# A change to a kernel

A Trainium2 kernel in Tile for eight cores. Each change is traced through the code before it is run; then its result is given, and at the end why.

## The inputs

From the reference program:

~~~python
D_MODEL = 1024
BATCH = 1
SEQ = 512
DEPTH = 1
HEAD_DIM = 64
DIFF_HEADS = 4
DIFF_QK = 2 * HEAD_DIM
DIFF_V = 2 * HEAD_DIM
DIFF_WIDTH = DIFF_HEADS * DIFF_V
SWA_Q_HEADS = 8
SWA_KV_HEADS = 2
SWA_GROUP = SWA_Q_HEADS // SWA_KV_HEADS
SWA_WIDTH = SWA_Q_HEADS * HEAD_DIM
WINDOW = 128
BLOCK = 128
MIX_WIDTH = DIFF_WIDTH + SWA_WIDTH
N_ATT_HEADS = SWA_Q_HEADS + DIFF_HEADS
COL_DQ = DIFF_HEADS * DIFF_QK
COL_DK = DIFF_HEADS * DIFF_QK
COL_DV = DIFF_HEADS * DIFF_V
COL_SQ = SWA_Q_HEADS * HEAD_DIM
COL_SK = SWA_KV_HEADS * HEAD_DIM
COL_SV = SWA_KV_HEADS * HEAD_DIM
IN_WIDTH = COL_DQ + COL_DK + COL_DV + COL_SQ + COL_SK + COL_SV
SPLITS = (COL_DQ, COL_DQ + COL_DK, COL_DQ + COL_DK + COL_DV, COL_DQ + COL_DK + COL_DV + COL_SQ, COL_DQ + COL_DK + COL_DV + COL_SQ + COL_SK)
PEER_HEADS = 8
N_KEYS = 128
N_EXPERTS = N_KEYS * N_KEYS
PEER_QUERY = 256
PEER_HALF = PEER_QUERY // 2
PEER_TOPK = 16
PEER_CHUNK = 128
LN_EPS = 1e-5
DEEPNORM_ALPHA = (2 * DEPTH) ** 0.25
def setup_float32(seed: int = 0) -> dict:
    key = jax.random.key(0)
    ks = jax.random.split(key, 20)
    f32 = jnp.float32
    def nrm(k, shape, s):
        return jax.random.normal(k, shape, f32) * s
    col = jnp.arange(IN_WIDTH)
    is_v = ((col >= SPLITS[1]) & (col < SPLITS[2])) | (col >= SPLITS[4])
    col_scale = jnp.where(is_v, DEEPNORM_BETA, 1.0).astype(f32)
    L, D = DEPTH, D_MODEL
    return {
        "x": nrm(ks[0], (BATCH, SEQ, D), 1.0),
        "c": nrm(ks[1], (BATCH, D), 1.0),
        "w_ada": nrm(ks[2], (L, D, 6 * D), D ** -0.5),
        "b_ada": nrm(ks[3], (L, 6 * D), 0.01),
        "w_in": nrm(ks[4], (L, D, IN_WIDTH), D ** -0.5) * col_scale,
        "lambda_q1": nrm(ks[5], (L, HEAD_DIM), 0.1),
        "lambda_k1": nrm(ks[6], (L, HEAD_DIM), 0.1),
        "lambda_q2": nrm(ks[7], (L, HEAD_DIM), 0.1),
        "lambda_k2": nrm(ks[8], (L, HEAD_DIM), 0.1),
        "subln_g": 1.0 + nrm(ks[9], (L, DIFF_V), 0.02),
        "sinks": nrm(ks[10], (L, SWA_Q_HEADS), 0.5),
        "w_out": nrm(ks[11], (L, MIX_WIDTH, D), MIX_WIDTH ** -0.5 * DEEPNORM_BETA),
        "ln1_g": 1.0 + nrm(ks[12], (L, D), 0.02),
        "ln1_b": nrm(ks[13], (L, D), 0.02),
        "w_pq": nrm(ks[14], (L, D, PEER_HEADS * PEER_QUERY), D ** -0.5),
        "sub_keys": nrm(ks[15], (L, PEER_HEADS, 2, N_KEYS, PEER_HALF), PEER_HALF ** -0.5),
        "u_tab": nrm(ks[16], (L, N_EXPERTS, D), D ** -0.5 * DEEPNORM_BETA),
        "v_tab": nrm(ks[17], (L, N_EXPERTS, D), DEEPNORM_BETA),
        "ln2_g": 1.0 + nrm(ks[18], (L, D), 0.02),
        "ln2_b": nrm(ks[19], (L, D), 0.02),
    }
def setup_float32(seed=0):
    import zlib
    import numpy as np
    out = dict(_drawn_inputs(seed))
    spreads = {}
    factors = {'b_ada': 4.283,
     'lambda_q1': 8.0,
     'lambda_k1': 3.389,
     'lambda_q2': 4.881,
     'lambda_k2': 6.329,
     'subln_g': 7.271,
     'sinks': 5.878,
     'ln2_g': 2.909,
     'ln2_b': 2.842}
    for name, (base, spread) in spreads.items():
        noise = np.random.default_rng([zlib.crc32(name.encode()), seed]).standard_normal(out[name].shape)
        drawn = base * np.exp(spread * noise) if base else spread * noise
        out[name] = __import__('jax').numpy.asarray(drawn.astype(out[name].dtype))
    for name, factor in factors.items():
        out[name] = (out[name] * factor).astype(out[name].dtype)
    return out
def setup_inputs():
    return {k: jnp.asarray(v).astype(jnp.bfloat16) for k, v in setup_float32(0).items()}
~~~

## The kernel

This version passes the check below. Parts that the changes do not touch are left out, as marked.

~~~python
import numpy as np
import concourse.bass as bass
from concourse import mybir
F32 = mybir.dt.float32
BF16 = mybir.dt.bfloat16
I32 = mybir.dt.int32
AF = mybir.ActivationFunctionType
ALU = mybir.AluOpType
AX = mybir.AxisListType
ALL = [list(range(8))]
ALPHA = 2.0 ** 0.25
EPS = 1e-5
LAMBDA_INIT = 0.2
NEG = -1e30
Q = 4
# ... lines 16 to 23 left out
class Plan:
    def __init__(self):
        self.ops = {}
        self.free = {"a": [0.0] * 4, "b": [0.0] * 4}
        self.eng = {}
        self.done = {}
        self.where = {}
        self.table = None
    def op(self, key, eng, fn=None, need=(), dur=0.1, at=0.0, take=None, give=None, prio=None, table=None):
        assert key not in self.ops, key
        if not isinstance(eng, dict):
            eng = {eng: dur}
        self.ops[key] = dict(key=key, eng=eng, fn=fn, need=list(need), at=at, take=take or {}, give=give or {}, prio=prio, table=table)
    def _rank(self):
# ... lines 38 to 43 left out
        def visit(k):
            if k not in rank:
                o = self.ops[k]
                rank[k] = min(o["eng"].values()) + 0.15 + max((visit(u) for u in users[k]), default=0.0)
            return rank[k]
        for k in list(self.ops):
            visit(k)
        for k, o in self.ops.items():
            o["rank"] = rank[k] + (o["prio"] or 0.0)
    def _start(self, o, e):
        t = max(o["at"], self.eng.get(e, 0.0) if e != "X" else 0.0)
        for n in o["need"]:
            t = max(t, self.done[n] + (0.08 if self.where[n] == e else 0.16))
        for tag, c in o["take"].items():
            if len(self.free[tag]) < c:
                return None
# ... lines 60 to 66 stand in the diff
            for k, o in left.items():
                if any(n not in self.done for n in o["need"]):
                    continue
                for e, d in o["eng"].items():
                    t = self._start(o, e)
                    if t is not None:
                        if o["table"] and o["table"] != self.table and e == "A":
                            d += 1.3
                        best.append((t, e, d, o))
            assert best, ("stuck", list(left))
            if until and all(k in optional for k in left) and min(b[0] for b in best) > self.done[until]:
                break
            clear = [b for b in best if b[3]["key"] not in guard["fill"] or not any(
                k in left and b[0] - 0.3 < t < b[0] + b[2] - 0.1 for k, (t, e) in guard["times"].items() if e == b[1])]
            best = clear or best
            t0 = min(b[0] for b in best)
            near = [b for b in best if b[0] <= t0 + 0.25]
            t, e, d, o = max(near, key=lambda b: (b[3]["rank"], -(b[0] + b[2])))
            k = o["key"]
            del left[k]
            end = t + d
            if e != "X":
                self.eng[e] = end
            if o["table"] and e == "A":
                self.table = o["table"]
            for tag, c in o["take"].items():
                self.free[tag] = sorted(self.free[tag])[c:]
            for tag, c in o["give"].items():
                self.free[tag] += [end + 0.1] * c
            self.done[k], self.where[k] = end, e
# ... lines 97 to 110 stand in the diff
    V, A, P, T, S = nc.vector, nc.scalar, nc.gpsimd, nc.tensor, nc.sync
    x, c, w_ada, b_ada, w_in = (ins[k] for k in ("x", "c", "w_ada", "b_ada", "w_in"))
    pid = S.partition_id()
# ... lines 114 to 116 left out
    def bc(ap, axis, n):
        a = ap.unsqueeze(axis)
        shape = list(a.shape)
        shape[axis] = n
        return a.to_broadcast(shape)
    def dep(inst, on, why):
        tc.add_manual_dep(inst.ins, on.ins.name, mybir.DependencyInfo(mybir.DependencyClass.Sync, mybir.DependencyReason.DATA), reason=why)
    def copy(e, out, in_):
        {"V": V.tensor_copy, "A": A.copy, "P": P.tensor_copy}[e](out, in_)
# ... lines 126 to 131 left out
    ):
# ... lines 133 to 136 left out
        G = {}
        def ps(shape, dt=F32, tag="a"):
            return psum.tile(shape, dt, tag=tag, name="ps_" + tag)
        def ps2(shape, dt=F32):
            return ps(shape, dt, tag="b")
# ... lines 142 to 153 left out
        hg = keep.tile([128, 2, 8, 4, 64], BF16, name="hg")
# ... lines 155 to 160 left out
        rowsc = early.tile([4, 128], BF16, name="rowsc")
        x_sb = early.tile([128, 4, 1024], BF16, name="x_sb")
# ... lines 163 to 165 left out
        slp = early.tile([128, 2], F32, name="slp")
        snk16 = keep.tile([128, 1], BF16, name="snk16")
        lqk = early.tile([128, 4, 64], BF16, name="lqk")
        rows = early.tile([33, 128], BF16, name="rows")
        wa2 = early.tile([128, 8, 512], BF16, name="wa2")
# ... lines 171 to 173 left out
        wo = early.tile([128, 8, 1024], BF16, name="wo")
        u_nat = [tables.tile([128, 1024], BF16, name="table", tag="table") for _ in range(16)]
        def wcol(off, n):
            return w_in[0, :, bass.ds(off, n)].rearrange("(k p) n -> p k n", p=128)
        half = pid // 2
        quar = pid // 4
        A.preload_act_table_set("natural_log_exp_and_others")
        A.dma_start(out=x_sb[:, 0:2, :], in_=x[0, 0:256, :].rearrange("(t p) d -> p t d", p=128))
        S.dma_start(out=c_sb[:], in_=c[0, :].rearrange("(p k) -> p k", k=8))
        S.dma_start(out=wa1[:], in_=w_ada[0, :, bass.ds(pid * 256, 256)].rearrange("(p k) n -> p k n", k=8))
        S.dma_start(out=rowsb[:], in_=b_ada[0, bass.ds(pid * 256, 256)].rearrange("(a b) -> a b", b=128))
        S.dma_start(out=wq[:, :, 0:64], in_=wcol(pid * 64, 64))
# ... lines 186 to 220 stand in the diff
        onesm = keep.tile([128, 128], BF16, name="onesm")
        V.memset(onesm[:], 1.0 / 1024)
        onesb = keep.tile([128, 128], BF16, name="onesb")
        V.memset(onesb[:], 1.0)
        epst = keep.tile([128, 1], F32, name="epst")
        V.memset(epst[:], EPS)
        dist = early.tile([128, 512], F32, name="dist")
        P.iota(dist[:], pattern=[[-1, 512]], base=384, channel_multiplier=1, allow_small_or_imprecise_dtypes=True)
        sel = keep.tile([128, 16], BF16, name="sel")
        V.tensor_reduce(out=sel[:], in_=ident[:].rearrange("p (r s) -> p s r", s=16), axis=AX.X, op=ALU.add)
        biasD = early.tile([128, 512], F32, name="biasD")
        biasS = early.tile([128, 256], F32, name="biasS")
        code = keep.tile([128, 2, 128], I32, name="code")
        slot = keep.tile([128, 100], I32, name="slot")
# ... lines 235 to 246 left out
        pl = Plan()
# ... lines 248 to 253 left out
        sc1p = keep.tile([128, 8], F32, name="sc1p")
        m1 = every1[:].rearrange("p r f -> p (r f)")
        m2 = every2[:].rearrange("p r f -> p (r f)")
        def xtr(h, g):
            G["xt", h, g] = tp = ps2([128, 1024], BF16)
            for t in range(2):
                for k in range(4):
                    T.transpose(tp[:, k * 256 + t * 128:k * 256 + (t + 1) * 128], x_sb[:, 2 * h + t, (4 * g + k) * 128:(4 * g + k + 1) * 128], ident[:])
        def xev(h, g, e):
            copy(e, xT[:, 4 * g:4 * g + 4, 256 * h:256 * h + 256], G["xt", h, g][:].rearrange("p (k t) -> p k t", k=4))
        def warm(n):
            junk = ps([128, 512])
            for j in range(n):
# ... lines 267 to 273 stand in the diff
            for f in range(nf):
                for k in range(8):
                    T.matmul(mp[:, f:f + 1], w[:, k, f * 128:(f + 1) * 128], cs[:, k:k + 1], start=(k == 0), stop=(k == 7))
        def mod_send(nf, boff, nm, every):
            mine = keep.tile([128, nf], F32, name="modm" + nm)
            m = V.tensor_tensor(mine[:], G["mv" + nm][:, 0:nf], prmb[:, boff:boff + nf], op=ALU.add)
            if nm == "1":
                dep(x_late, m, "let the modulation pass first")
            G["mine" + nm] = mine
        def brow():
            G["rp"] = rp = ps2([128, 1024], BF16)
            T.transpose(rp[:, 0:2], rowsb[:], ident[0:2, 0:2])
        op("rp", "T", brow, at=14.6, dur=0.1, take={"b": 1}, prio=20, need=["mv1"])
        op("prmb", "V", lambda: V.tensor_copy(prmb[:, 0:2], G["rp"][:, 0:2]), need=["rp"], dur=0.07, give={"b": 1})
# ... lines 288 to 301 stand in the diff
        op("bSs", "P", bias_s, need=["bS"], dur=0.7)
        op("wvd", "P", lambda: P.tensor_copy(wv[:, :, 192:256], wv[:, :, 128:192]), at=21.4, dur=0.55, prio=10)
        op("iotaJ", "P", lambda: P.iota(iotaJ[:], pattern=[[1, 128], [0, 16]], base=0, channel_multiplier=0, allow_small_or_imprecise_dtypes=True), dur=2.4, at=26.0)
        q1 = early.tile([128, 512], BF16, name="q1")
        k1 = early.tile([128, 512], BF16, name="k1")
        vv = early.tile([128, 4, 256], BF16, name="vv")
        def hmod(e, k, h):
            c0 = slice(256 * h, 256 * h + 256)
            if e == "V":
                V.tensor_scalar(hT[:, k, c0], xT[:, k, c0], sc1p[:, k:k + 1], m1[:, k:k + 1], op0=ALU.mult, op1=ALU.add)
            else:
                A.activation(hT[:, k, c0], xT[:, k, c0], AF.Identity, scale=sc1p[:, k:k + 1], bias=m1[:, k:k + 1])
        def qk(k, h):
            c0 = slice(256 * h, 256 * h + 256)
            if k == 0:
                G["qp", h], G["kp", h] = ps([128, 256]), ps([128, 256])
            T.matmul(G["qp", h][:], wq[:, k, :], hT[:, k, c0], start=(k == 0), stop=(k == 7))
# ... lines 319 to 328 stand in the diff
                T.matmul(vp[:], hT[:, k, t * 128:(t + 1) * 128], wv[:, k, :], start=(k == 0), stop=(k == 7))
        for t in range(4):
            op(f"vp{t}", "T", lambda t=t: vproj(t), need=["wvd", f"qk{t // 2}7"], dur=1.0, take={"a": 1}, prio=-3)
            op(f"ve{t}", {"V": 0.34, "A": 0.28}, lambda e, t=t: copy(e, vv[:, t, :], G["vp", t][:]), need=[f"vp{t}"], give={"a": 1}, prio=-3)
        items = [(0, 1), (1, 1), (0, 0), (1, 0), (0, 3), (1, 3), (0, 2), (1, 2)]
        att = early.tile([128, 8, 2, 64], BF16, name="att")
        stat = keep.tile([128, 8, 4], F32, name="stat")
        it = []
        for n, (kind, b) in enumerate(items):
            if kind == 0:
                k0, kw, bias = 0, 128 * (b + 1), biasD[:, 384 - 128 * b:512]
            elif b == 0:
                k0, kw, bias = 0, 128, biasS[:, 128:256]
            else:
                k0, kw, bias = 128 * (b - 1), 256, biasS[:, :]
# ... lines 344 to 348 left out
                op(f"smx{n}", "V", lambda sm=sm, kw=kw: V.tensor_copy(sm[:, kw:kw + 1], snk[:, 1:2]), need=["snk"], dur=0.07)
        def smm(d):
            r = slice(64 * d["kind"], 64 * d["kind"] + 64)
            d["sp"] = ps([128, 512])
# ... lines 353 to 373 left out
        for n, d in enumerate(it):
# ... lines 375 to 382 left out
            op(f"pv{n}", "T", lambda d=d: pv(d), need=[f"cp{n}"] + [f"ve{t}" for t in kbs] + ([f"pv{n - 1}"] if kind else []), dur=0.02 + kw / 128 * 0.08, take=None if kind else {"b": 1})
            if kind:
                op(f"oe{b}", {"V": 0.34, "A": 0.28}, lambda e, b=b: copy(e, att[:, 2 * b:2 * b + 2, :, :], G["o", b][:].rearrange("p (k s t) -> p s k t", k=2, s=2)), need=[f"pv{n}"], give={"b": 1})
        op("gatt", "P", lambda: gather("att", atr_f, att[:].rearrange("p s k t -> p s (k t)"), "R p S f -> S p R f", "rearrange"), need=[f"oe{b}" for b in range(4)])
        op("Xatt", "X", need=["gatt"], dur=2.2)
        prm = keep.tile([128, 33], F32, name="prm")
        lam = keep.tile([128, 4], F32, name="lam")
        lpr = early.tile([128, 2, 64], F32, name="lpr")
        sgl = keep.tile([128, 1], F32, name="sgl")
        aG = keep.tile([128, 16], F32, name="aG")
        nlam = lam[:, 3:4]
# ... lines 394 to 400 stand in the diff
        def rows_t():
            G["rows"] = rp = ps2([128, 1024], BF16)
            T.transpose(rp[:, 0:33], rows[:], ident[0:33, 0:33])
            T.transpose(rp[:, 64:68], rowsc[:], ident[0:4, 0:4])
# ... lines 405 to 411 stand in the diff
            V.tensor_reduce(out=lam[:, 0:2], in_=lpr[:], axis=AX.X, op=ALU.add)
        def lam_c():
            V.tensor_tensor(lam[:, 2:3], lam[:, 1:2], lam[:, 0:1], op=ALU.subtract)
# ... lines 415 to 421 stand in the diff
            V.tensor_scalar(sc2p[:], m2[:, 16:24], 1.0, None, op0=ALU.add)
            V.tensor_tensor(G2[:], sc2p[:], prm[:, 0:8], op=ALU.mult)
            V.tensor_tensor(B2[:], sc2p[:], prm[:, 8:16], op=ALU.mult)
            V.tensor_tensor(B2[:], B2[:], m2[:, 8:16], op=ALU.add)
# ... lines 426 to 429 left out
        wkf = keep.tile([128, 8, 256], BF16, name="wkf")
        uT = keep.tile([128, 8, 2048], BF16, name="uT")
        def xo_t():
            G["xo"] = tp = ps2([128, 1024], BF16)
# ... lines 434 to 437 left out
        def wp_t(p):
            G["wp", p] = tp = ps2([128, 1024], BF16)
            for k in range(8):
                T.transpose(tp[:, k * 128:(k + 1) * 128], wpq[:, k, p * 128:(p + 1) * 128], ident[:])
        def sk_t():
            G["sk"] = tp = ps2([128, 1024], BF16)
# ... lines 444 to 450 left out
                    T.matmul(wp[:, (j * 2 + p) * 128:(j * 2 + p + 1) * 128], wpT[:, p, k * 128:(k + 1) * 128], skT[:, p, :], start=True, stop=True)
        def utr(il):
            G["u", il] = tp = ps2([128, 1024], BF16)
# ... lines 454 to 462 stand in the diff
            op(f"fe{k2}", {"V": 0.6, "A": 0.48}, lambda e, k2=k2: copy(e, wkf[:, 2 * k2:2 * k2 + 2, :], G["f", k2][:].rearrange("p (j n) -> p j n", j=2)), need=[f"fo{k2}"], give={"a": 1}, prio=-9)
        for il in range(16):
            op(f"ut{il}", "T", lambda il=il: utr(il), at=at_u[il], dur=0.5, take={"b": 1}, prio=-10)
            op(f"ue{il}", {"V": 0.6, "A": 0.9}, lambda e, il=il: copy(e, uT[:, :, il * 128:(il + 1) * 128], G["u", il][:].rearrange("p (k e) -> p k e", k=8)), need=[f"ut{il}"], give={"b": 1}, prio=-10)
# ... lines 467 to 523 left out
        def rsq(mr):
            A.activation(mr[:, 1, :], mr[:, 2, :], AF.Ln)
            A.activation(mr[:, 1, :], mr[:, 1, :], AF.Exp, scale=-0.5)
# ... lines 527 to 540 left out
        def ln_e():
            for k in (4, 5):
                V.tensor_scalar(h2[:, k, :], z[:, k, :], G2[:, k:k + 1], B2[:, k:k + 1], op0=ALU.mult, op1=ALU.add)
        def x1_all():
            P.tensor_tensor(z[:, lo], z[:, lo], bc(G["mr"][:, 1, :], 1, 4), op=ALU.mult)
            for k in range(8):
                P.tensor_scalar(x1[:, k, :], z[:, k, :], aG[:, k:k + 1], aG[:, 8 + k:9 + k], op0=ALU.mult, op1=ALU.add)
        op("mom", "V", mom1, need=["st1"], dur=0.75, give={"a": 1}, prio=8)
        op("rsq", "A", lambda: rsq(G["mr"]), need=["mom"], dur=0.5, prio=8)
        op("lnA", "V", ln_a, need=["mom", "gb"], dur=0.8, prio=8)
        op("lnB", "V", ln_b, need=["lnA", "rsq"], dur=0.8, prio=8)
        op("gh0", "P", lambda: gather("h0", hg_f[0], h2[:, lo].rearrange("p k t -> p (k t)"), "R p f -> S p R f"), need=["lnB"], prio=8)
        op("lnC", "V", ln_c, need=["lnB"], dur=0.8, prio=8)
        op("lnD", "A", ln_d, need=["lnC"], dur=0.7, prio=8)
# ... lines 555 to 560 stand in the diff
                G["d", il] = ps([128, 512])
            for k in (k for g in gs_ for k in range(4 * g, 4 * g + 4)):
                T.matmul(G["d", il][:].rearrange("p (r t) -> p r t", r=8), uT[:, k, il * 128:(il + 1) * 128], hg[:, k // 4, :, k % 4, :], start=(k == 0), stop=(k == 7))
        op("Xh0", "X", need=["gh0"], dur=2.8)
        EARLY = 2
        for il in range(EARLY):
            op(f"dl{il}", "T", lambda il=il: dense(il, (0,)), need=["Xh0", f"ue{il}"], dur=1.05, take={"a": 1}, prio=-5)
        tabs = [f"u{s}{il}" for s in "te" for il in range(16)] + [f"dl{il}" for il in range(EARLY)]
        pl.run(until="Xh", optional=tabs, fill=tabs + ["wpt0", "wpt1", "wpe0", "wpe1", "skt", "ske", "iotaJ"] + [f"f{s}{k}" for s in "oe" for k in range(4)])
# ... lines 570 to 575 stand in the diff
        work_cm = tc.sbuf_pool(name="work", bufs=2, reuse_waits="tile")
        work = work_cm.__enter__()
        man_cm = tc.manual_schedule()
        man_cm.__enter__()
# ... lines 580 to 584 left out
        orecv = [late.tile([128, 1024], BF16, name="orecv%d" % q) for q in range(Q)]
        hq = [work.tile([128, 8, 8, 16], BF16, name="hq") for q in range(Q)]
        parts = {0: [(0, 512), (512, 1024)], 1: [(0, 512), (512, 1024)], 2: [(0, 512), (512, 1024)], 3: [(0, 512), (512, 768), (768, 1024)]}
        sends = {q: [(0, 1024)] if q < 3 else parts[3] for q in range(Q)}
# ... lines 589 to 602 stand in the diff
            return t
        def topk_a(q):
            emb = wtile(q, "emb", [128, 2, 128], I32)
            V.scalar_tensor_tensor(emb[:].rearrange("p a b -> p (a b)"), G["sc", q][:, 0:256].bitcast(I32), -128, code[:].rearrange("p a b -> p (a b)"), op0=ALU.bitwise_and, op1=ALU.bitwise_or)
        def topk_b(q):
            embf = R[q]["emb"][:].bitcast(F32)
# ... lines 609 to 617 left out
            V.tensor_tensor(cand[:, 0:64].rearrange("p (a b) -> p a b", a=4), bc(v16[:, 0, 0:4], 2, 16), bc(v16[:, 1, :], 1, 4), op=ALU.add)
            V.tensor_tensor(cand[:, 64:100].rearrange("p (a b) -> p a b", a=12), bc(v16[:, 0, 4:16], 2, 3), bc(v16[:, 1, 0:3], 1, 12), op=ALU.add)
# ... lines 620 to 625 left out
            cef = ce[:].bitcast(F32)
            t16 = wtile(q, "t16", [128, 16], F32)
            crest = wtile(q, "crest", [128, 100], F32)
# ... lines 629 to 639 stand in the diff
            V.tensor_scalar(ab[:, 0, :], t16[:].bitcast(I32), 4, 15, op0=ALU.logical_shift_right, op1=ALU.bitwise_and)
            V.tensor_scalar(ab[:, 1, :], t16[:].bitcast(I32), 15, None, op0=ALU.bitwise_and)
            abf = wtile(q, "abf", [128, 2, 16], BF16)
            V.tensor_copy(abf[:], ab[:])
            eq = wtile(q, "eq", [128, 2, 16, 16], BF16)
            V.tensor_tensor(eq[:], bc(abf[:], 2, 16), iotaA[:], op=ALU.is_equal)
            V.tensor_tensor(eq[:], eq[:], bc(iif[:], 3, 16), op=ALU.mult)
# ... lines 647 to 653 stand in the diff
            G["ix", q] = tp = ps2([128, 1024], BF16)
            for n in range(3):
                T.transpose(tp[0:16, n * 128:(n + 1) * 128], R[q]["ijg"][:, n, :], ident[:])
        def idx_e(e, q):
            isend = wtile(q, "isend", [16, 8, 48], BF16)
            copy(e, isend[:].rearrange("k r (n s) -> k n r s", n=3), G["ix", q][0:16, 0:384].rearrange("k (n r s) -> k n r s", n=3, r=8))
# ... lines 660 to 683 left out
        def load_v():
            vl = []
            for k in range(16):
                v_nat.append(tables.tile([128, 1024], BF16, name="table", tag="table"))
# ... lines 688 to 718 left out
        def f1s(q, a, b):
            a, b = a // 128, b // 128
            A.activation(R[q]["zz2"][:, a:b, 1, :], R[q]["z2"][:, a:b], AF.Square)
# ... lines 722 to 733 left out
            V.tensor_tensor(z2[:], z2[:], bc(R[q]["mr2"][:, 0, :], 1, 8), op=ALU.subtract)
            V.tensor_tensor(z2[:], z2[:], bc(prm[:, 16:24], 2, 16), op=ALU.mult)
        def f2b(q):
            z2 = R[q]["z2"]
            zo = wtile(q, "zo", [128, 8, 16], BF16)
            V.tensor_tensor(z2[:], z2[:], bc(R[q]["mr2"][:, 1, :], 1, 8), op=ALU.mult)
            V.tensor_tensor(zo[:], z2[:], bc(prm[:, 24:32], 2, 16), op=ALU.add)
        def f3(q, g):
            G["f3", q, g] = tp = ps2([128, 1024], BF16)
            for k in range(*((0, 3), (3, 8))[g]):
                T.transpose(tp[0:16, k * 128:(k + 1) * 128], R[q]["zo"][:, k, :], ident[:])
        def f3e(q, g):
            if "osend" not in R[q]:
                wtile(q, "osend", [16, 1024], BF16)
            a, b = ((0, 384), (384, 1024))[g]
            (V.tensor_copy if g else A.copy)(R[q]["osend"][:, a:b], G["f3", q, g][0:16, a:b])
# ... lines 750 to 764 stand in the diff
            op(f"Xi{q}", "X", need=[f"gi{q}"], dur=2.3)
            op(f"oa{q}", "V", lambda q=q: onehot_a(q), need=[f"Xi{q}", "iotaJ"], dur=1.15, prio=40)
            op(f"ob{q}", "V", lambda q=q: onehot_b(q), need=[f"Xi{q}", "iotaJ"], dur=1.15, prio=40)
            op(f"oc{q}", "V", lambda q=q: onehot_c(q), need=[f"ob{q}"], dur=1.2, prio=40)
            for s4 in range(4):
                op(f"wm{q}{s4}", "T", lambda q=q, s4=s4: w_mm(q, s4), need=[f"oa{q}", f"oc{q}"], dur=0.28, take={"b": 1}, prio=50)
                op(f"we{q}{s4}", {"A": 0.48, "V": 0.61}, lambda e, q=q, s4=s4: w_ev(e, q, s4), need=[f"wm{q}{s4}"], give={"b": 1}, prio=50)
            op(f"gw{q}", "P", lambda q=q: gather(f"w{q}", wr_f[q], R[q]["wsend"][:].rearrange("p (c i) s -> p c (i s)", c=8), "R p S f -> S p R f", "rearrange"), need=[f"we{q}{s}" for s in range(4)])
            op(f"Xw{q}", "X", need=[f"gw{q}"], dur=3.2)
            for a, b in groups.get(q, [(0, 4), (4, 8), (8, 12), (12, 16)]):
# ... lines 775 to 781 stand in the diff
            gq = groups.get(q, [(0, 4), (4, 8), (8, 12), (12, 16)])
            runs = [[(n, gr) for n in range(2)] for gr in gq] if q < 3 else [[(n, gr)] for n in range(3) for gr in gq]
            last = {}
            first = set()
            for j, run in enumerate(runs):
                key = f"vm{q}_{j}"
                a, b = run[0][1]
                cols = sum(parts[q][n][1] - parts[q][n][0] for n, _ in run)
                new = [n for n, _ in run if n not in first]
                first.update(new)
                op(key, "T", lambda q=q, run=run: [vmm(q, n, [i]) for i in range(*run[0][1]) for n, _ in run], need=[f"mk{q}_{a}", "vload"] + ([prev] if prev else []),
                   dur=(b - a) * cols / 1024 * 0.52, take={"a": len(new)} if new else None)
                prev = key
                for n, _ in run:
                    last[n] = key
            for n in range(len(parts[q])):
                op(f"ve{q}_{n}", {"V": 0.1 + 0.00098 * (parts[q][n][1] - parts[q][n][0]), "A": 0.05 + 0.00083 * (parts[q][n][1] - parts[q][n][0])}, lambda e, q=q, n=n: v_ev(e, q, n), need=[last[n]], give={"a": 1}, prio=30)
            for a, b in sends[q]:
                op(f"gv{q}_{a}", "P", lambda q=q, a=a, b=b: gather(f"v{q}_{a}", vrecv[q][:, a:b], R[q]["vsend"][:, a:b], "R (S s) f -> S (R s) f", "rearrange"),
                   need=[f"ve{q}_{n}" for n, (c0, c1) in enumerate(parts[q]) if c0 >= a and c1 <= b])
# ... lines 802 to 812 stand in the diff
                op(f"f3{q}{g}", "T", lambda q=q, g=g: f3(q, g), need=[f"fb{q}"], dur=0.27, take={"b": 1}, prio=200)
                op(f"fe{q}{g}", "V" if g else "A", lambda q=q, g=g: f3e(q, g), need=[f"f3{q}{g}"], dur=0.45, give={"b": 1}, prio=40)
            op(f"go{q}", "P", lambda q=q: gather(f"o{q}", orecv[q][:], R[q]["osend"][:], "R s f -> S (R s) f"), need=[f"fe{q}{g}" for g in range(2)])
            op(f"Xo{q}", "X", need=[f"go{q}"], dur=2.6)
            op(f"so{q}", "S", lambda q=q: store(q), need=[f"Xo{q}"], dur=0.6)
        pl.run()
# ... lines 819 to 822 left out
~~~

## The check

Each version is built for the chip and then run in the instruction-level simulator with its race detector on. The run must end, and the outputs must be finite and agree with the reference within bounds. A version can fail by a data race, a semaphore race, a deadlock, NaN or inf, wrong values, a read of memory that it has not written, or a refusal by the build. The simulator fills memory that was never written with NaN and refuses most reads of bytes that still belong to an earlier tile. Tile gives a tile its slot at its first write; tiles of one tag take their slots in the order in which the code first writes them, while other ready work may be reordered; a deadlock over slots is found when the kernel is built.

## Change 1, to the kernel above

~~~diff
--- before.py
+++ after.py
@@ -60,7 +60,7 @@
             t = max(t, sorted(self.free[tag])[c - 1])
         return t
     def _go(self, left, until, optional, skip, guard, emit):
-        left = {k: o for k, o in left.items() if k not in skip}
+        left = {k: o for k, o in left.items() if k not in skip and not any(n in skip and n not in self.done for n in o["need"])}
         times = {}
         while left:
             best = []
@@ -97,14 +97,19 @@
             times[k] = (t, e)
             if emit and o["fn"]:
                 o["fn"](e) if len(o["eng"]) > 1 else o["fn"]()
+            if emit and guard["fill"] and k not in guard["fill"] and abs(t - guard["times"].get(k, (t, e))[0]) > 0.15:
+                guard["times"] = self._chain(left, guard["fill"])
         return left, times
+    def _chain(self, ops, fill):
+        keep = ({t: list(f) for t, f in self.free.items()}, dict(self.eng), dict(self.done), dict(self.where), self.table)
+        times = self._go(ops, None, (), fill, {"fill": (), "times": {}}, False)[1]
+        self.free, self.eng, self.done, self.where, self.table = keep
+        return times
     def run(self, until=None, optional=(), fill=()):
         self._rank()
         guard = {"fill": (), "times": {}}
         if fill:
-            keep = ({t: list(f) for t, f in self.free.items()}, dict(self.eng), dict(self.done), dict(self.where), self.table)
-            guard = {"fill": set(fill), "times": self._go(self.ops, None, (), set(fill), guard, False)[1]}
-            self.free, self.eng, self.done, self.where, self.table = keep
+            guard = {"fill": set(fill), "times": self._chain(self.ops, set(fill))}
         self.ops = self._go(self.ops, until, optional, (), guard, True)[0]
 def kernel(tc, ins, outs):
     nc = tc.nc
@@ -186,35 +191,35 @@
         S.dma_start(out=wk[:, :, 0:64], in_=wcol(pid * 64 + 512, 64))
         S.dma_start(out=wq[:, :, 64:128], in_=wcol(pid * 64 + 1536, 64))
         S.dma_start(out=wk[:, :, 64:128], in_=wcol(quar * 64 + 2048, 64))
-        x_late = S.dma_start(out=x_sb[:, 2:4, :], in_=x[0, 256:512, :].rearrange("(t p) d -> p t d", p=128))
         S.dma_start(out=slp[:], in_=slopes_d[bass.ds(pid, 1), :].to_broadcast([128, 2]))
         S.dma_start(out=snk16[:], in_=ins["sinks"][0:1, bass.ds(pid, 1)].to_broadcast([128, 1]))
+        S.dma_start(out=rowsc[:], in_=b_ada[0, bass.ds(pid * 512 + 2048, 512)].rearrange("(a b) -> a b", b=128))
+        for i, k in enumerate(("ln1_g", "ln1_b", "ln2_g", "ln2_b")):
+            S.dma_start(out=rows[i * 8:(i + 1) * 8, :], in_=ins[k][0, :].rearrange("(a b) -> a b", b=128))
+        S.dma_start(out=rows[32:33, :], in_=ins["subln_g"][:, :])
+        x_late = S.dma_start(out=x_sb[:, 2:4, :], in_=x[0, 256:512, :].rearrange("(t p) d -> p t d", p=128))
         bulk = [S.dma_start(out=wv[:, :, 0:128], in_=wcol(half * 128 + 1024, 128)),
                 S.dma_start(out=wv[:, :, 128:192], in_=wcol(quar * 64 + 2176, 64))]
-        S.dma_start(out=rowsc[:], in_=b_ada[0, bass.ds(pid * 512 + 2048, 512)].rearrange("(a b) -> a b", b=128))
+        for i, k in enumerate(("lambda_q1", "lambda_q2", "lambda_k1", "lambda_k2")):
+            S.dma_start(out=lqk[:, i, :], in_=ins[k][0:1, :].to_broadcast([128, 64]))
         wa2v = w_ada[0, :, bass.ds(pid * 512 + 2048, 512)].rearrange("(p k) n -> p k n", k=8)
         for i in range(4):
             bulk.append(S.dma_start(out=wa2[:, 2 * i:2 * i + 2, :], in_=wa2v[:, 2 * i:2 * i + 2, :]))
-        for i, k in enumerate(("ln1_g", "ln1_b", "ln2_g", "ln2_b")):
-            S.dma_start(out=rows[i * 8:(i + 1) * 8, :], in_=ins[k][0, :].rearrange("(a b) -> a b", b=128))
-        S.dma_start(out=rows[32:33, :], in_=ins["subln_g"][:, :])
-        for i, k in enumerate(("lambda_q1", "lambda_q2", "lambda_k1", "lambda_k2")):
-            S.dma_start(out=lqk[:, i, :], in_=ins[k][0:1, :].to_broadcast([128, 64]))
+        def load_u(a, b):
+            for k in range(a, b):
+                bulk.append(S.dma_start(out=u_nat[k][:], in_=ins["u_tab"][0, k * 128:(k + 1) * 128, :]))
+        load_u(0, 2)
         bulk.append(S.dma_start(out=xo[:], in_=x[0, bass.ds(pid * 64, 64), :]))
+        for k in (4, 5, 6, 7, 0, 1, 2, 3):
+            bulk.append(S.dma_start(out=wo[:, k, :], in_=ins["w_out"][0, k * 128:(k + 1) * 128, :]))
         bulk.append(S.dma_start(out=sk[:], in_=ins["sub_keys"][0, 0].rearrange("s n d -> n s d")))
         for i in range(2):
             bulk.append(S.dma_start(out=wpq[:, 4 * i:4 * i + 4, :], in_=ins["w_pq"][0, 512 * i:512 * i + 512].rearrange("(k p) n -> p k n", p=128)))
-        def load_u(a, b):
-            for k in range(a, b):
-                bulk.append(S.dma_start(out=u_nat[k][:], in_=ins["u_tab"][0, k * 128:(k + 1) * 128, :]))
-        load_u(0, 4)
-        for k in (4, 5, 6, 7, 0, 1, 2, 3):
-            bulk.append(S.dma_start(out=wo[:, k, :], in_=ins["w_out"][0, k * 128:(k + 1) * 128, :]))
-        load_u(4, 16)
+        load_u(2, 16)
         for i in range(4, len(bulk)):
             dep(bulk[i], bulk[i - 4], "keep the transfer queue short for the exchanges")
-        at_u = [28.0 + 0.8 * i for i in range(4)] + [37.6 + 0.8 * i for i in range(12)]
-        at_wo = 37.0
+        at_u = [25.9, 26.7] + [36.9 + 0.8 * i for i in range(14)]
+        at_wo = 33.4
         ident = keep.tile([128, 128], BF16, name="ident")
         V.memset(ident[:], 1.0)
         P.affine_select(out=ident[:], in_=ident[:], pattern=[[-1, 128]], compare_op=ALU.is_equal, fill=0.0, base=0, channel_multiplier=1)
@@ -267,7 +272,7 @@
                 T.matmul(junk[:], ident[:], x_sb[:, 0, 0:512], start=True, stop=True)
         for h in range(2):
             for g in range(2):
-                op(f"xt{h}{g}", "T", lambda h=h, g=g: xtr(h, g), dur=0.85, at=12.8 + 6.2 * h, take={"b": 1}, prio=5)
+                op(f"xt{h}{g}", "T", lambda h=h, g=g: xtr(h, g), dur=0.85, at=12.8 + 6.3 * h, take={"b": 1}, prio=5)
                 op(f"xe{h}{g}", {"V": 0.6, "A": 0.9}, lambda e, h=h, g=g: xev(h, g, e), need=[f"xt{h}{g}"], give={"b": 1})
         def matvec(w, nf, nm):
             G["mv" + nm] = mp = ps([128, 512])
@@ -288,14 +293,14 @@
         op("mv1", "T", lambda: matvec(wa1, 2, "1"), at=14.5, dur=0.5, take={"a": 1}, prio=40)
         op("mm1", "V", lambda: mod_send(2, 0, "1", every1), need=["mv1", "prmb"], dur=0.07, give={"a": 1}, prio=20)
         op("g1", "P", lambda: gather("m1", every1[:], G["mine1"][:], "R p f -> S p R f"), need=["mm1"])
-        op("X1", "X", need=["g1"], dur=2.9)
+        op("X1", "X", need=["g1"], dur=1.05)
         op("sc1p", "V", lambda: V.tensor_scalar(sc1p[:], m1[:, 8:16], 1.0, None, op0=ALU.add), need=["X1"], dur=0.07)
         op("warm1", "T", lambda: warm(4), need=["mv1", "rp"], dur=1.5, take={"a": 1}, give={"a": 1})
         snk = keep.tile([128, 2], F32, name="snk")
-        op("snk", "V", lambda: V.tensor_scalar(snk[:, 1:2], snk16[:], -1.0, None, op0=ALU.mult), at=19.5, dur=0.07)
-        op("bD", "V", lambda: V.tensor_scalar(biasD[:], dist[:], slp[:, 0:1], None, op0=ALU.mult), at=19.5, dur=0.4, prio=-8)
+        op("snk", "V", lambda: V.tensor_scalar(snk[:, 1:2], snk16[:], -1.0, None, op0=ALU.mult), at=17.4, dur=0.07)
+        op("bD", "V", lambda: V.tensor_scalar(biasD[:], dist[:], slp[:, 0:1], None, op0=ALU.mult), at=17.4, dur=0.4)
         op("bDs", "P", lambda: P.affine_select(out=biasD[:], in_=biasD[:], pattern=[[-1, 512]], compare_op=ALU.is_ge, fill=NEG, base=384, channel_multiplier=1), need=["bD"], dur=0.56)
-        op("bS", "V", lambda: V.tensor_scalar(biasS[:], dist[:, 256:512], slp[:, 1:2], None, op0=ALU.mult), at=19.5, dur=0.26, prio=-8)
+        op("bS", "V", lambda: V.tensor_scalar(biasS[:], dist[:, 256:512], slp[:, 1:2], None, op0=ALU.mult), at=17.4, dur=0.26)
         def bias_s():
             P.affine_select(out=biasS[:], in_=biasS[:], pattern=[[-1, 256]], compare_op=ALU.is_ge, fill=NEG, base=128, channel_multiplier=1)
             P.affine_select(out=biasS[:], in_=biasS[:], pattern=[[1, 256]], compare_op=ALU.is_ge, fill=NEG, base=-1, channel_multiplier=-1)
@@ -319,10 +324,10 @@
             T.matmul(G["kp", h][:], wk[:, k, :], hT[:, k, c0], start=(k == 0), stop=(k == 7))
         for h in range(2):
             for k in range(8):
-                op(f"h{h}{k}", {"V": 0.2, "A": 0.42}, lambda e, k=k, h=h: hmod(e, k, h), need=["sc1p", f"xe{h}{k // 4}"])
-                op(f"qk{h}{k}", "T", lambda k=k, h=h: qk(k, h), need=[f"h{h}{k}"] + ([f"qk{h}{k - 1}"] if k else []), dur=0.24, at=17.0, take={"a": 2} if k == 0 else None, prio=10)
-            op(f"q1{h}", "A", lambda h=h: A.activation(q1[:, 256 * h:256 * h + 256], G["qp", h][:], AF.Copy, scale=0.125), need=[f"qk{h}7"], dur=0.27, give={"a": 1})
-            op(f"k1{h}", "V", lambda h=h: V.tensor_copy(k1[:, 256 * h:256 * h + 256], G["kp", h][:]), need=[f"qk{h}7"], dur=0.34, give={"a": 1})
+                op(f"h{h}{k}", {"V": 0.2, "A": 0.42}, lambda e, k=k, h=h: hmod(e, k, h), need=["sc1p", f"xe{h}{k // 4}"], prio=10 - 10 * h)
+                op(f"qk{h}{k}", "T", lambda k=k, h=h: qk(k, h), need=[f"h{h}{k}"] + ([f"qk{h}{k - 1}"] if k else []), dur=0.24, at=17.0, take={"a": 2} if k == 0 else None, prio=20 - 10 * h)
+            op(f"q1{h}", "A", lambda h=h: A.activation(q1[:, 256 * h:256 * h + 256], G["qp", h][:], AF.Copy, scale=0.125), need=[f"qk{h}7"], dur=0.27, give={"a": 1}, prio=10)
+            op(f"k1{h}", "V", lambda h=h: V.tensor_copy(k1[:, 256 * h:256 * h + 256], G["kp", h][:]), need=[f"qk{h}7"], dur=0.34, give={"a": 1}, prio=10)
         def vproj(t):
             G["vp", t] = vp = ps([128, 256])
             for k in range(8):
@@ -394,7 +399,7 @@
         sc2p = keep.tile([128, 8], F32, name="sc2p")
         G2 = keep.tile([128, 8], F32, name="G2")
         B2 = keep.tile([128, 8], F32, name="B2")
-        op("mv2", "T", lambda: matvec(wa2, 4, "2"), at=24.5, dur=0.9, take={"a": 1}, prio=-4)
+        op("mv2", "T", lambda: matvec(wa2, 4, "2"), at=25.0, dur=0.9, take={"a": 1}, prio=-4)
         op("mm2", "V", lambda: mod_send(4, 2, "2", every2), need=["mv2", "prm"], dur=0.07, give={"a": 1}, prio=-4)
         op("g2", "P", lambda: gather("m2", every2[:], G["mine2"][:], "R p f -> S p R f"), need=["mm2"])
         op("X2", "X", need=["g2"], dur=3.0)
@@ -405,7 +410,7 @@
         def rows_e():
             V.tensor_copy(prm[:], G["rows"][:, 0:33])
             V.tensor_copy(prmb[:, 2:6], G["rows"][:, 64:68])
-        op("rows", "T", rows_t, at=26.0, dur=0.1, take={"b": 1}, prio=-5)
+        op("rows", "T", rows_t, at=21.0, dur=0.1, take={"b": 1}, prio=-5)
         op("prm", "V", rows_e, need=["rows"], dur=0.2, give={"b": 1}, prio=-5)
         def lam_a():
             V.tensor_tensor(lpr[:], lqk[:, 0:2, :], lqk[:, 2:4, :], op=ALU.mult)
@@ -415,7 +420,7 @@
             V.tensor_scalar(lam[:, 3:4], lam[:, 2:3], LAMBDA_INIT, None, op0=ALU.subtract)
             V.tensor_scalar(sgl[:], prm[:, 32:33], 1.0 - LAMBDA_INIT, None, op0=ALU.mult)
             V.tensor_scalar(aG[:], prm[:, 0:16], ALPHA, None, op0=ALU.mult)
-        op("lamA", "V", lam_a, at=29.0, dur=0.5, prio=-4)
+        op("lamA", "V", lam_a, at=23.5, dur=0.5, prio=-4)
         op("lamB", "A", lambda: A.activation(lam[:, 0:2], lam[:, 0:2], AF.Exp), need=["lamA"], dur=0.1, prio=-4)
         op("lamC", "V", lam_c, need=["lamB", "prm"], dur=0.4, prio=-4)
         def gb():
@@ -454,9 +459,9 @@
             for k in range(8):
                 T.transpose(tp[:, k * 128:(k + 1) * 128], u_nat[il][:, k * 128:(k + 1) * 128], ident[:])
         for p in range(2):
-            op(f"wpt{p}", "T", lambda p=p: wp_t(p), at=28.0, dur=0.5, take={"b": 1}, prio=-9)
+            op(f"wpt{p}", "T", lambda p=p: wp_t(p), at=36.2, dur=0.5, take={"b": 1}, prio=-9)
             op(f"wpe{p}", {"V": 0.6, "A": 0.9}, lambda e, p=p: copy(e, wpT[:, p, :], G["wp", p][:]), need=[f"wpt{p}"], give={"b": 1}, prio=-9)
-        op("skt", "T", sk_t, at=27.0, dur=0.1, take={"b": 1}, prio=-9)
+        op("skt", "T", sk_t, at=34.8, dur=0.1, take={"b": 1}, prio=-9)
         op("ske", {"V": 0.2, "A": 0.26}, lambda e: copy(e, skT[:], G["sk"][:, 0:256].rearrange("p (a b) -> p a b", a=2)), need=["skt"], give={"b": 1}, prio=-9)
         for k2 in range(4):
             op(f"fo{k2}", "T", lambda k2=k2: fold(k2), need=["wpe0", "wpe1", "ske"], dur=0.43, take={"a": 1}, prio=-9)
@@ -555,6 +560,7 @@
         op("lnE", "V", ln_e, need=["lnC"], dur=0.46, prio=8)
         op("gh1", "P", lambda: gather("h1", hg_f[1], h2[:, hi].rearrange("p k t -> p (k t)"), "R p f -> S p R f"), need=["lnD", "lnE", "gh0"], prio=8)
         op("Xh", "X", need=["gh1"], dur=3.3)
+        op("gelus", "A", lambda: A.preload_act_table_set("gelu_and_others"), need=["rsq", "lamB"], dur=1.3)
         op("x1", "P", x1_all, need=["gh1", "lamC"], dur=3.6)
         def dense(il, gs_):
             if ("d", il) not in G:
@@ -570,6 +576,9 @@
         lane["cm"].__exit__(None, None, None)
         man_cm.__exit__(None, None, None)
         early_cm.__exit__(None, None, None)
+        for k, o in pl.ops.items():
+            if k[:2] in ("ut", "ue"):
+                o["prio"] = 3.0
         late_cm = tc.sbuf_pool(name="late", bufs=1, reuse_waits="tile")
         late = late_cm.__enter__()
         ga = late.tile([128, 16, 512], BF16, name="ga")
@@ -589,14 +598,13 @@
         names = [f"i{q}" for q in range(Q)] + [f"w{q}" for q in range(Q)] + [f"v{q}_{a}" for q in range(Q) for a, b in sends[q]] + [f"o{q}" for q in range(Q)]
         bufs = [t[:] for t in irs] + wr_f + [vrecv[q][:, a:b] for q in range(Q) for a, b in sends[q]] + [t[:] for t in orecv]
         open_lanes(names, bufs, "post")
-        def relayout(e, q):
-            for g in range(2):
-                i = (V.tensor_copy if e == "V" else A.copy)(hq[q][:, 4 * g:4 * g + 4], hg[:, g, :, :, q * 16:(q + 1) * 16].rearrange("p r k s -> p k r s"))
-            G["rl", q] = i
-        def score(q):
-            G["sc", q] = sp = ps2([128, 512])
-            for k in range(8):
-                T.matmul(sp[:, 0:256], hq[q][:, k].rearrange("p r s -> p (r s)"), wkf[:, k, :], start=(k == 0), stop=(k == 7))
+        def relayout(e, q, g):
+            G["rl", q] = {"V": V.tensor_copy, "A": A.copy, "P": P.tensor_copy}[e](hq[q][:, 4 * g:4 * g + 4], hg[:, g, :, :, q * 16:(q + 1) * 16].rearrange("p r k s -> p k r s"))
+        def score(q, g):
+            if g == 0:
+                G["sc", q] = ps2([128, 512])
+            for k in range(4 * g, 4 * g + 4):
+                T.matmul(G["sc", q][:, 0:256], hq[q][:, k].rearrange("p r s -> p (r s)"), wkf[:, k, :], start=(k == 0), stop=(k == 7))
         R = [dict() for q in range(Q)]
         def wtile(q, nm, shape, dt):
             R[q][nm] = t = work.tile(shape, dt, name=nm)
@@ -629,11 +637,11 @@
             gs = wtile(q, "gs", [128, 4], F32)
             V.max(out=t16[:, 0:8], in_=cef)
             V.match_replace(out=crest[:], in_to_replace=t16[:, 0:8], in_values=cef, imm_value=-3e38)
-            V.tensor_scalar(gs[:, 0:1], t16[:, 0:1], -1.0, None, op0=ALU.mult)
+            V.tensor_scalar(gs[:, 0:1], t16[:, 0:1], -0.5, None, op0=ALU.mult)
             V.max(out=t16[:, 8:16], in_=crest[:])
         def topk_e(q):
             ge = wtile(q, "ge", [128, 16], F32)
-            A.activation(ge[:], R[q]["t16"][:], AF.Exp, bias=R[q]["gs"][:, 0:1], accum_out=R[q]["gs"][:, 1:2])
+            A.activation(ge[:], R[q]["t16"][:], AF.Tanh, scale=0.5, bias=R[q]["gs"][:, 0:1])
         def topk_c(q):
             t16, iif = R[q]["t16"], R[q]["iif"]
             ab = wtile(q, "ab", [128, 2, 16], I32)
@@ -647,7 +655,11 @@
             ijg = wtile(q, "ijg", [128, 3, 16], BF16)
             V.tensor_reduce(out=ijg[:, 0:2, :], in_=eq[:].rearrange("p s a k -> p s k a"), axis=AX.X, op=ALU.add)
         def topk_d(q):
-            gs = R[q]["gs"]
+            gs, ge = R[q]["gs"], R[q]["ge"]
+            V.tensor_scalar(ge[:], ge[:], -1.0, 1.0, op0=ALU.mult, op1=ALU.add)
+            V.reciprocal(ge[:], ge[:])
+            V.tensor_scalar(ge[:], ge[:], 2.0, -1.0, op0=ALU.mult, op1=ALU.add)
+            V.tensor_reduce(out=gs[:, 1:2], in_=ge[:], axis=AX.X, op=ALU.add)
             V.reciprocal(gs[:, 2:3], gs[:, 1:2])
             V.tensor_scalar(R[q]["ijg"][:, 2, :], R[q]["ge"][:], gs[:, 2:3], None, op0=ALU.mult)
         def idx_t(q):
@@ -750,15 +762,16 @@
         def store(q):
             S.dma_start(out=outs[0][0].rearrange("(r q s) d -> q r s d", r=8, q=Q)[q], in_=orecv[q][:])
         groups = {0: [(0, 4), (4, 8), (8, 12), (12, 14), (14, 15), (15, 16)]}
-        op("vload", "S", load_v, need=["rl0"], dur=14.0)
+        op("vload", "S", load_v, need=["rl01"], dur=14.0)
         for q in range(Q):
-            op(f"rl{q}", {"V": 0.45, "A": 1.05}, lambda e, q=q: relayout(e, q), need=["Xh"], prio=0 if q == 0 else -5)
-            op(f"sc{q}", "T", lambda q=q: score(q), need=[f"rl{q}"] + [f"fe{k}" for k in range(4)], dur=1.05, take={"b": 1}, prio=60 - 10 * q)
-            op(f"ta{q}", "V", lambda q=q: topk_a(q), need=[f"sc{q}"], dur=0.4, give={"b": 1}, prio=40)
+            for g in range(2):
+                op(f"rl{q}{g}", {"V": 0.22, "A": 0.53, "P": 0.75}, lambda e, q=q, g=g: relayout(e, q, g), need=["Xh" if g else "Xh0"] + ([f"sc{q - 2}1"] if q > 1 else []), prio=20 if q == 0 else -5)
+                op(f"sc{q}{g}", "T", lambda q=q, g=g: score(q, g), need=[f"rl{q}{g}"] + [f"fe{k}" for k in (range(4) if g == 0 else ())] + ([f"sc{q}0"] if g else []), dur=0.55, take=None if g else {"b": 1}, prio=60 - 10 * q)
+            op(f"ta{q}", "V", lambda q=q: topk_a(q), need=[f"sc{q}1"], dur=0.4, give={"b": 1}, prio=40)
             op(f"tb{q}", "V", lambda q=q: topk_b(q), need=[f"ta{q}"], dur=3.0, prio=40)
-            op(f"te{q}", "A", lambda q=q: topk_e(q), need=[f"tb{q}"], dur=0.3, table="exp")
+            op(f"te{q}", "A", lambda q=q: topk_e(q), need=[f"tb{q}"], dur=0.3, prio=40)
             op(f"tc{q}", "V", lambda q=q: topk_c(q), need=[f"tb{q}"], dur=2.2, prio=40)
-            op(f"td{q}", "V", lambda q=q: topk_d(q), need=[f"tc{q}", f"te{q}"], dur=0.25, prio=40)
+            op(f"td{q}", "V", lambda q=q: topk_d(q), need=[f"tc{q}", f"te{q}"], dur=0.6, prio=40)
             op(f"it{q}", "T", lambda q=q: idx_t(q), need=[f"td{q}"], dur=0.3, take={"b": 1}, prio=50)
             op(f"ie{q}", {"A": 0.37, "V": 0.35}, lambda e, q=q: idx_e(e, q), need=[f"it{q}"], give={"b": 1}, prio=50)
             op(f"gi{q}", "P", lambda q=q: gather(f"i{q}", irs[q][:], R[q]["isend"][:], "R k S f -> S (R k) f", "rearrange"), need=[f"ie{q}"])
@@ -775,7 +788,7 @@
                 op(f"mk{q}_{a}", "V", lambda q=q, a=a, b=b: mask(q, a, b), need=[f"Xw{q}"] + [f"ge{i}" for i in range(a, b)], dur=0.08 + 0.065 * (b - a))
         for il in range(16):
             op(f"d{il}", "T", lambda il=il: dense(il, (1,) if il < EARLY else (0, 1)), need=["Xh", f"ue{il}"] + ([f"dl{il}"] if il < EARLY else []), dur=1.05 if il < EARLY else 2.1, take=None if il < EARLY else {"a": 1}, prio=-0.01 * il)
-            op(f"ge{il}", "A", lambda il=il: A.activation(ga[:, il, :], G["d", il][:], AF.Gelu), need=[f"d{il}"], dur=0.5, give={"a": 1}, table="gelu", prio=20)
+            op(f"ge{il}", "A", lambda il=il: A.activation(ga[:, il, :], G["d", il][:], AF.Gelu), need=[f"d{il}"], dur=0.5, give={"a": 1}, prio=20)
         op("lnexp", "A", lambda: A.preload_act_table_set("natural_log_exp_and_others"), need=[f"ge{i}" for i in range(16)] + [f"te{q}" for q in range(Q)], dur=1.3)
         prev = None
         for q in range(Q):
@@ -802,11 +815,11 @@
                 op(f"Xv{q}_{a}", "X", need=[f"gv{q}_{a}"], dur=2.4)
                 op(f"f1{q}_{a}", "T", lambda q=q, a=a, b=b: f1(q, a, b), need=[f"Xv{q}_{a}"], dur=0.1 + (b - a) / 1024 * 0.15, take={"b": 1}, prio=200)
                 op(f"fz{q}_{a}", "V", lambda q=q, a=a, b=b: f1z(q, a, b), need=[f"f1{q}_{a}", "x1"], dur=0.5, give={"b": 1}, prio=40)
-                op(f"fs{q}_{a}", "A", lambda q=q, a=a, b=b: f1s(q, a, b), need=[f"fz{q}_{a}", "lnexp"], dur=0.2, prio=40)
+                op(f"fs{q}_{a}", "A", lambda q=q, a=a, b=b: f1s(q, a, b), need=[f"fz{q}_{a}"], dur=0.2, prio=40)
                 op(f"fc{q}_{a}", "V", lambda q=q, a=a, b=b: f1c(q, a, b), need=[f"fz{q}_{a}"], dur=0.14, prio=40)
                 op(f"f2{q}_{a}", "T", lambda q=q, a=a, b=b: f2(q, a, b), need=[f"fs{q}_{a}", f"fc{q}_{a}"] + ([f"f2{q}_{pa}" for pa, pb in sends[q] if pb == a]), dur=0.05 + (b - a) / 1024 * 0.15, take=None if a else {"b": 1}, prio=200)
             op(f"fm{q}", "V", lambda q=q: f2m(q), need=[f"f2{q}_{sends[q][-1][0]}"], dur=0.7, give={"b": 1}, prio=40)
-            op(f"fr{q}", "A", lambda q=q: rsq(R[q]["mr2"]), need=[f"fm{q}"], dur=0.4, prio=40)
+            op(f"fr{q}", "A", lambda q=q: rsq(R[q]["mr2"]), need=[f"fm{q}", "lnexp"], dur=0.4, prio=40)
             op(f"fa{q}", "V", lambda q=q: f2a(q), need=[f"fm{q}"], dur=0.5, prio=40)
             op(f"fb{q}", "V", lambda q=q: f2b(q), need=[f"fa{q}", f"fr{q}"], dur=0.5, prio=40)
             for g in range(2):
~~~

### Trace

1. Hunks in order.
   - `_go` drops ops whose need is a skipped, undone op. `_chain` repeats the dry run during emission.
   - The S-queue loads are reordered, with new `bulk` membership order, `at_u` and `at_wo`.
   - `xt`, `X1`, `snk`, `bD`, `bS`, `h`, `qk`, `mv2`, `rows`, `lamA`, `wpt`, `skt` get other times, durations or priorities.
   - `gelus` is added on A. `ut`/`ue` get prio 3 before the second run.
   - `relayout` and `score` are split over g (tile `hq`, PSUM tag b), and P becomes a third engine for `relayout`.
   - The gate exponential becomes Tanh plus vector arithmetic (`ge`, `gs`). `vload` needs `rl01`.
   - The `table` arguments go. `lnexp` moves from `fs` to `fr`.

2. Planner state. `_chain` copies each list in `self.free`, plus `eng`, `done`, `where` and `table`. Inside `_go`, `self.free[tag] += ...` changes lists in place, but the copies are put back. The inner call has `emit` False and `"fill": ()`, so it neither emits nor recurses. In the second `pl.run()` fill is empty, so `guard["fill"]` is false and no chain runs.

3. Can a dry run strand an op? The new filter removes only direct dependents of skipped ops. The fill list names `ut`, `ue`, `dl`, `wpt`, `wpe`, `skt`, `ske`, `iotaJ`, `fo`, `fe`. The printed needs on these in the first run come from ops in that same list, so no second-level dependent appears.
   A second form remains: at a mid-run `_chain`, fill ops may hold slots whose giving ops (`ue`, `fe`) are skipped. If all four b slots were held and a later non-fill op took b, `assert best` would stop the build. By 34.8 only `ut0` and `ut1` (25.9, 26.7) can hold b for fills. `skt` and `wpt` start at 34.8 and 36.2, and `ut2` at 36.9, late in the chain, with `ue` on two engines. The printed late ops `mom` to `lnE` take no b. Some takers are left out, so this stays a small residual, not a finding.

4. S queue. `x_late` waits for V's `m` through `dep(x_late, m, ...)`, and everything after it on S waits too. What precedes `m`? `mv1` reads `wa1` and `cs`; `rp`, which `prmb` needs, reads `rowsb`. Those loads are issued earlier. The V ops that could stand ahead of `mm1` (about 15.5) must not need later loads. `snk`, `bD` and `bS` at 17.4 read `snk16` and `slp`, still ahead of `x_late`. `rows` at 21.0 reads `rows` and `rowsc`, now ahead of it as well. `lamA` at 23.5 reads `lqk`, issued after `x_late`, but it stands after `mm1` on V. T's `xt1g` cannot start before 19.1, after `mv1`. No cycle.

5. `bulk` is now wv (2), wa2 (4), u0, u1, xo, wo (8), sk, wpq (2), u2 to u15. For i = 4 the wa2 load waits for the first wv; for i = 8 xo waits for wa2's third piece; the last load, u15, waits for u11. Every dependency points backwards on one queue. `u_nat` is still first written 0, 1, 2, ..., 15. Each moved tile is still written by one load before its reader, and Tile orders that reader by the DMA's completion.

6. `X1` at 1.05 changes only the planner's estimate: the op has no fn. `sc1p` reads `every1` through `m1`, so an early estimate makes V wait. Would V then block its own send? `mm1` precedes `g1`, which precedes `X1` and `sc1p`, so the send does not depend on it.

7. Split relayout. g = 0 copies `hg[:, 0]` into `hq[q][:, 0:4]`; g = 1 copies `hg[:, 1]` into 4:8. These are disjoint and together cover 8. Needs are `Xh0` and `Xh`. On P both operands are SBUF, so the PSUM ban does not matter. The arrival wait inside `gather` is left out; `dense(il, (0,))` already reads that half after `Xh0`.

8. `hq` has two slots. q = 0 and q = 1 take them. `rl20` and `rl21` need `sc01`, the last reader of `hq[0]`; `rl30` and `rl31` need `sc11`. So a reused slot is requested only after its last reader is emitted.

9. Split score. `sc{q}0` allocates the bank, k = 0 has `start=True`, and k = 1 to 3 add. `sc{q}1` runs k = 4 to 7 with start False and stop at 7. Could another matmul clear the bits between? The Trainium skill says a first-flag matmul clears its own bank and quadrants only, and this tile keeps its bank until `ta{q}` reads it. `sc{q}1` needs `sc{q}0`, and TensorE matmuls run in program order. The bank is held while waiting for `rl{q}1`, which needs no b slot, so there is no slot cycle.

10. `G["rl", q]` now holds whichever half was emitted last. `vload` needs `rl01`, so the entry exists for q = 0. Any use in `load_v` is partly left out. The v tiles reuse `table` slots after their u transposes, and nothing those transposes need waits behind the v loads on S. Raising `ut` and `ue` to 3 only moves them earlier.

11. Gate arithmetic. With y = t − tmax ≤ 0, bias is −0.5·tmax and scale 0.5, so `ge` = tanh(y/2) in [−1, 0]. Then 1 − ge lies in [1, 2], the reciprocal in [0.5, 1], and 2r − 1 in [0, 1]. Identity: 2/(1 − tanh(y/2)) − 1 = e^y. At y = 0 it gives 1; at y = −2, tanh(−1) = −0.7616, 2/1.7616 − 1 = 0.1353 = e^−2. The sum is about 1 or more, so no division by zero. Small gates carry an absolute error of table size, negligible after bf16 `ijg`.

12. `gs[:, 1:2]` lost its accumulator writer; is it read unwritten? `topk_d` writes it by `tensor_reduce`, in fp32, before the reciprocal reads it. `td` needs `te`, so Tile orders A's write of `ge` before V's in-place updates.

13. Activation sets. `gelus` follows `rsq` and `lamB`; the remaining functions are Gelu, Tanh, Square, Identity and copies, then `fr` with Ln and Exp after `lnexp`. Is Tanh in the gelu set? The Trainium skill does not list it there, but says a load is placed before every activation that needs one, so a miss costs time. `fs` may precede `lnexp`, since Square needs no logarithm set.

14. Space: no tile is added or enlarged.

15. Weighing. No fault was found. The riskiest new access is the early half-read of `hg` into `hq`, closed by `"Xh" if g else "Xh0"` and by `sc{q - 2}1` for the slot. What remains is the planner assertion of step 3 and the omitted synchronisation in `gather`. The forecast is a pass.

Verdict before the run: it passes the check (chance of passing: 80 in 100).

### Result

The version passed the check.

## Why change 1 passed

A near version deadlocked:

~~~text
concourse.bass_interp.DeadlockException: Deadlock detected!
Tile hq_950 (needed by I-957, InstTensorCopy from kernel.py::602) is waiting for a slot of tag 'hq' (without tag= or offset=, a tile's tag is its name) of pool 'work' (bufs=2); all of that tag's slots are held by hq_948, hq_949.
If the tiles on a line above must be live at the same time, raise bufs= for their tag or give some of them another tag.
Core 0, ins I-958, InstTensorCopy from kernel.py::602 deadlocked waiting for instruction I-957, InstTensorCopy from kernel.py::602 to start in instruction I-958
[cut]
~~~

From that version to this one:

~~~diff
--- before.py
+++ after.py
@@ -766,5 +766,5 @@
         for q in range(Q):
             for g in range(2):
-                op(f"rl{q}{g}", {"V": 0.22, "A": 0.53, "P": 0.75}, lambda e, q=q, g=g: relayout(e, q, g), need=["Xh" if g else "Xh0"], prio=20 if q == 0 else -5)
+                op(f"rl{q}{g}", {"V": 0.22, "A": 0.53, "P": 0.75}, lambda e, q=q, g=g: relayout(e, q, g), need=["Xh" if g else "Xh0"] + ([f"sc{q - 2}1"] if q > 1 else []), prio=20 if q == 0 else -5)
                 op(f"sc{q}{g}", "T", lambda q=q, g=g: score(q, g), need=[f"rl{q}{g}"] + [f"fe{k}" for k in (range(4) if g == 0 else ())] + ([f"sc{q}0"] if g else []), dur=0.55, take=None if g else {"b": 1}, prio=60 - 10 * q)
             op(f"ta{q}", "V", lambda q=q: topk_a(q), need=[f"sc{q}1"], dur=0.4, give={"b": 1}, prio=40)
~~~

The easiest place to break is the two-slot tag of `hq = [work.tile([128, 8, 8, 16], BF16, name="hq") for q in range(Q)]`, four tiles in a pool with `bufs=2`. `Plan` counts only tags a and b, so nothing in it models these slots.

Before the change a relayout wrote both halves in one op after `Xh`, and the first one ranked above the others. Its score therefore never needed a relayout queued behind a later tile's. With the split alone the first halves need only `Xh0` and the second halves `Xh`, so a third tile's first half may be emitted before the first tile's second half. A slot is freed only by the last reader, `sc{q}1`, which needs that second half.

The added `([f"sc{q - 2}1"] if q > 1 else [])` lets tiles 2 and 3 be written only after the final score of tiles 0 and 1 is emitted. The near version differs in that line alone: `hq_950` waits while `hq_948` and `hq_949` hold both slots, and I-958 waits for I-957 to start. That a missing second half is stuck behind I-957 is likely; the message does not name it. The slot rule comes from the message and the code.

On a chip. No chip run of this version is shown, and a pass in the simulator leaves that open.

The trace in hindsight. The forecast was right. Step 8 decided it: "`rl20` and `rl21` need `sc01`, the last reader of `hq[0]`; `rl30` and `rl31` need `sc11`", which matches the printed needs and the near version's message. Two side remarks are wrong, and nothing turns on either. Step 5 says that each moved tile is written by one load, but `rows` takes five, `lqk` four and `wo` eight, all issued on S ahead of their readers. Step 4 calls `snk16` and `slp` "still ahead of `x_late`", but before the change `x_late` was issued ahead of both. Recounted: in step 5, entry 8 of `bulk` is xo and waits for entry 4, and u15 waits for u11; in step 4, 12.8 + 6.3 = 19.1; in step 11, 2/1.7616 − 1 = 0.1353.

Steps 3, 7 and 10 rested partly on left-out lines: other takers of slots, `gather`, `load_v`. The pass settles the planner assertion of step 3 for this build and, in the simulator only, the synchronisation and accuracy doubts. Step 13's set membership of Tanh stays open as to cost.

To carry over. When an op that fills a tile is split into halves with different needs, and the tag has fewer slots than tiles, check under `manual_schedule` that the last reader of the tile whose slot a later tile takes neither is, nor waits for, anything emitted behind that later tile's first write on the same engine. A planner that counts other tags does not see this.
